# A change to a kernel

A Trainium2 kernel in raw Bass. Each change is traced through the code before it is run; then its result is given, and at the end why.

## The inputs

From the reference program:

~~~python
D_MODEL = 1024
BATCH = 1
SEQ = 512
DEPTH = 2
DEC_BATCH = 8
DEC_SEQ = 1
PAST_LEN = 2048
PAGE_SIZE = 128
EPS = 1e-6
N_SUB = 3
MACARON_W = 0.5
D_FF = 2816
HG_HEADS = 8
HG_KEY = 128
HG_VAL = 128
HG_WIDTH = HG_HEADS * HG_VAL
HG_CHUNK = 64
SSM_HEADS = 16
SSM_HEAD_DIM = 64
SSM_INNER = SSM_HEADS * SSM_HEAD_DIM
SSM_GROUPS = 4
SSM_STATE = 128
SSM_CONV = 4
SSM_CONV_CH = SSM_INNER + 2 * SSM_GROUPS * SSM_STATE
SSM_CHUNK = 64
AB_SIZES = (HG_HEADS * HG_KEY, HG_HEADS * HG_KEY, HG_WIDTH, HG_WIDTH, SSM_INNER, SSM_CONV_CH, SSM_HEADS)
AB_IN = sum(AB_SIZES)
AB_OUT = HG_WIDTH + SSM_INNER
MLA_HEADS = 16
MLA_Q_RANK = 512
MLA_KV_RANK = 256
MLA_NOPE = 128
MLA_ROPE = 64
MLA_V = 128
MLA_SCALE = (MLA_NOPE + MLA_ROPE) ** -0.5
ROPE_THETA = 10000.0
Q_BLOCK = 128
kernel_name = "hgrn2_ssd_mla_macaron_adaln_step"
F32 = jnp.float32
~~~

The reference program's inputs, by name, type and shape:

~~~text
x_prompt: float32 [1, 512, 1024]
x_sample: float32 [8, 1, 1024]
c_prompt: float32 [1, 1024]
c_sample: float32 [8, 1024]
state_hgrn: float32 [8, 8, 128, 128]
state_ssm: float32 [8, 16, 128, 64]
state_conv: float32 [8, 3, 2048]
cache_ckv: float32 [160, 128, 256]
cache_kpe: float32 [160, 128, 64]
page_table: int32 [8, 16]
ada_w: float32 [2, 1024, 9216]
ada_b: float32 [2, 9216]
norm_pre: float32 [2, 3, 1024]
norm_post: float32 [2, 3, 1024]
ffn_wg: float32 [2, 2, 1024, 2816]
ffn_wu: float32 [2, 2, 1024, 2816]
ffn_wd: float32 [2, 2, 2816, 1024]
w_in_ab: float32 [1024, 7184]
w_out_ab: float32 [2048, 1024]
hg_lb_logits: float32 [3, 1024]
hg_norm: float32 [1024]
ssm_conv_w: float32 [4, 2048]
ssm_conv_b: float32 [2048]
ssm_dt_bias: float32 [16]
ssm_a_log: float32 [16]
ssm_d: float32 [16]
ssm_norm: float32 [1024]
mla_w_dq: float32 [1024, 512]
mla_g_q: float32 [512]
mla_w_uq: float32 [512, 3072]
mla_w_dkv: float32 [1024, 320]
mla_g_kv: float32 [256]
mla_w_uk: float32 [256, 16, 128]
mla_w_uv: float32 [256, 16, 128]
mla_w_o: float32 [2048, 1024]
~~~

## The kernel

This version passes the check below. Parts that the changes do not touch are left out, as marked.

~~~python
from contextlib import ExitStack
import numpy as np
import concourse.bass as bass
from concourse import mybir
F32 = mybir.dt.float32
F32R = mybir.dt.float32r
BF16 = mybir.dt.bfloat16
I32 = mybir.dt.int32
ALU = mybir.AluOpType
ACT = mybir.ActivationFunctionType
AX_X = mybir.AxisListType.X
P = 128
D = 1024
DC = D // P
NP_ = 512
NB = 8
T = NP_ + NB
HT = T // 2
# ... lines 19 to 22 left out
CH = 128
NCH = NP_ // CH
LEVELS = (64, 32, 16, 8, 4, 2, 1)
HG = 8
SG_ = 4
GH = 4
HD = 64
MH = 16
RC = 2
ROPE = 64
# ... lines 33 to 35 left out
QR_ = 32
# ... lines 37 to 40 left out
_COLS = {}
_WIDTH = []
# ... lines 43 to 48 left out
        _COLS[_name] = (_table, _at, _at + _n)
        _at += _n
    _WIDTH.append(_at)
def constants():
# ... lines 53 to 69 left out
    half = ROPE // 2
# ... lines 71 to 76 left out
    perm[(r // ROPE) * ROPE + (r + half) % ROPE, r] = 1
    put("perm", perm)
    put("fold", (r[:, None] % QR_ == r[None, :] % QR_).astype(np.float32))
# ... lines 80 to 87 stand in the diff
FFN0_DONE, HGRN_DONE, FFN3_DONE = 2, 3, 8
WS = 24
LOADS = {}
# ... lines 91 to 117 left out
def build_program(nc, A, O):
    ctx = ExitStack()
    with ctx:
        def sb(name, shape, dt=F32):
            return ctx.enter_context(nc.sbuf_tensor(name, shape, dt))
        def shared(name, width, *layouts):
            seen = []
            for layout in layouts:
                with ExitStack() as inner:
                    seen.append([inner.enter_context(nc.sbuf_tensor(n, shape, dt)) for n, shape, dt in layout])
            return [sb(name, [P, width])] + seen
        def sem(name):
            return ctx.enter_context(nc.semaphore(name))
# ... lines 131 to 138 stand in the diff
        MOD = sb("modulation", [P, NMOD, NSEQ])
        AM = sb("pre_scale", [P, DC, NSEQ])
        GM = sb("post_scale", [P, DC, NSEQ])
        CS = sb("silu_c", [P, DC, QR_])
        W = sb("weight_ring", [P, 2, WS * P])
        AD, (GWH, GWB) = shared("ada_chunks", 3 * DC * P,
                                [("hgrn_w_hi", [P, 2, DC * P], F32R), ("hgrn_w_bf", [P, 2, DC * P], BF16)])
# ... lines 146 to 148 left out
        HGRN_END = 18304
        PARTS, (WH, WB, WL_, SILU), (CT2, MSK) = shared(
# ... lines 151 to 164 stand in the diff
            table, a0, a1 = _COLS[name]
            return (CT, CT2)[table][0:rows, a0:a1]
        IDENT, ONES = const("ident"), const("ones")
        class Arena:
            def __init__(self, t, start=0):
                self.t, self.at = t, start
            def take(self, *shape, rows=P):
                n = int(np.prod(shape))
                ap = self.t[0:rows, self.at:self.at + n]
                self.at += n
                assert self.at <= self.t.shape[1], self.at
                if len(shape) == 1:
                    return ap
                names = "abcd"[:len(shape)]
                return ap.rearrange(f"p ({' '.join(names)}) -> p {' '.join(names)}",
                                    **{k: v for k, v in zip(names, shape)})
        NORMED = Arena(BIG).take(DC, T)
        ar = Arena(MST)
# ... lines 183 to 185 left out
        ar = Arena(BIG)
        OC = ar.take(16, T)
# ... lines 188 to 193 left out
        QS, KK, FG, GS = ar.take(T), ar.take(T), ar.take(T), ar.take(T)
# ... lines 195 to 199 left out
        QI = ar.take(NP_)
# ... lines 201 to 206 stand in the diff
        assert ar.at <= HGRN_END - 2 * NB * P
        yar = Arena(Y.rearrange("p a b -> p (a b)"))
        DL = yar.take(len(LEVELS), NP_)
# ... lines 210 to 212 left out
        ar = Arena(BIG, mix0)
# ... lines 214 to 218 left out
        DTW = ar.take(DC, 16)
# ... lines 220 to 224 left out
        DTS = ar.take(16, rows=NB)
        DTG = ar.take(NCH, GH)
# ... lines 227 to 238 stand in the diff
        CBM = ar.take(NCH, P)
# ... lines 240 to 247 stand in the diff
        CEX = yar.take(GH, NP_)
        SUU = CV[:, 0:2, :]
        ar = Arena(BIG, mix0)
# ... lines 251 to 262 left out
        QR = ar.take(T)
        SQL = ar.take(2, T)
        ar = Arena(BIG, mla0)
# ... lines 266 to 289 left out
        HEAD_W = 8 * P
# ... lines 291 to 306 left out
        w_free = sem("w_free")
        ada_arrived = sem("ada_arrived")
        mod_ready = sem("mod_ready")
        mod_sums = sem("mod_sums")
# ... lines 311 to 320 left out
        w_hi_ready = sem("w_hi_ready")
        w_bf_ready = sem("w_bf_ready")
        w_rest_ready = sem("w_rest_ready")
        part_done = sem("part_done")
# ... lines 325 to 352 left out
        h_ptk = sem("h_ptk")
        h_att = sem("h_att")
# ... lines 355 to 362 left out
        g_in = sem("g_in")
# ... lines 364 to 370 stand in the diff
        g_z = sem("g_z")
# ... lines 372 to 446 left out
        def fencer(eng):
            state = [0]
            def fence():
                state[0] += 1
                eng.drain().then_inc(stage_done, 1)
                eng.wait_ge(stage_done, 3 * state[0])
            return fence
        def pair(bank, cols=HT, rows=P):
            return PS[0:rows, bank:bank + 2, 0:cols]
        def two(ap):
            return ap.rearrange("p (a b) -> p a b", a=2)
        def apart(eng):
            eng.sem_inc(wait_passed, 1)
        def w_ready(pe, base, i, jj):
            slot = (base + jj) % 2
            pe.wait_ge(w_arrived[slot], i * 16 + 16 * ((base + jj) // 2 + 1))
            return slot
        GROUPS = {}
        n_groups = 0
        for s in range(6):
            for stage, loads, tiles_ in ((("up", s), FC, 2 * DC), (("down", s), DC, 2 * DC if s % 3 == 1 else FC)):
# ... lines 468 to 473 stand in the diff
        FFN_OF = {0: 0, 2: 1, 3: 2, 5: 3}
        NORM_OF = {0: 0, 1: 1, 2: 2, 3: 3, 5: 4}
        FORGET, QUERY, GATE, VALUE = range(4)
# ... lines 477 to 482 stand in the diff
        def per_load(stage):
            return -(-GROUPS[stage][2] // DC)
# ... lines 485 to 509 left out
        XBANK, ZBANK = (4, 2, 0, 6), (2, 0)
        @block.sync
        def _(sp):
# ... lines 513 to 519 left out
            def load(base, i, jj, tiles, src):
                slot = (base + jj) % 2
                sp.wait_ge(w_free, i * 2 + (base + jj + 1))
                sp.dma_start(W[:, slot, 0:tiles * P], src).then_inc(w_arrived[slot], 16)
# ... lines 524 to 528 left out
            def down(s, src, tiles, first):
                base = LOADS["down", s]
                def weights(i, jj):
                    load(base, i, jj, tiles, src[i * 2 + (first + jj)])
                def ada(i, jj):
# ... lines 534 to 542 stand in the diff
                        weights(i, jj)
                        ada(i, jj)
            with sp.Fori(0, NMOD // 6) as i:
# ... lines 546 to 596 left out
        def _(pool):
# ... lines 598 to 651 left out
        def _(pe):
            fence = fencer(pe)
            pe.sem_inc(w_free, 2)
            def product(bank, weights, moving, rows=P):
                n = len(weights)
                for k in range(n):
                    for hf in range(2):
                        last = pe.matmul(PS[0:rows, bank + hf, 0:HT], weights[k], moving[k][:, hf * HT:(hf + 1) * HT],
                                         start=(k == 0), stop=(k == n - 1))
                return last
            def tiles(slot, first, n):
                return [W[:, slot, (first + k) * P:(first + k + 1) * P] for k in range(n)]
# ... lines 664 to 668 left out
            def one_tile(bank, buf, k, chunk, hi, bf, rest, start, stop, weights=None):
                w_hi, w_bf, w_rest = weights or (WH, WB, WL_)
                for w, x in ((w_hi, hi), (w_bf, rest), (w_rest, bf)):
                    for hf in range(2):
                        last = pe.matmul(PS[:, bank + hf, 0:HT], w[:, buf, k * P:(k + 1) * P],
# ... lines 674 to 686 stand in the diff
                    for k in range(n):
                        for hf in range(2):
                            last = pe.matmul(PS[:, bank + hf, 0:HT], w[:, buf, k * P:(k + 1) * P],
                                             x[:, first + k, hf * HT:(hf + 1) * HT],
                                             start=start and w is w_hi and k == 0,
                                             stop=stop and w is w_rest and k == n - 1)
                return last
            def rows_of(buf, n):
                return [buf[:, k, :] for k in range(n)]
# ... lines 696 to 724 left out
            def ffn_up(s, f):
# ... lines 726 to 728 left out
                def first_step():
                    g, buf = group(("up", s), 0, 0, 0)
# ... lines 731 to 740 left out
                def step(i, jj):
                    pe.wait_ge(gu_taken, i * 2 + (f * FC + jj + 1))
                    for j in range(2):
                        g, buf = group(("up", s), i, jj, j)
# ... lines 745 to 751 left out
            def down(s):
# ... lines 753 to 760 left out
                def step(i, jj, before=None, after_up=False):
# ... lines 762 to 767 left out
                    for j in range(groups):
                        g, buf = group(stage, i, jj, j)
# ... lines 770 to 775 left out
                        if before:
                            pe.wait_ge(w_bf_ready, g + 1)
                            pe.wait_ge(w_rest_ready, g + 1)
                            product_by_tile(2 * jj, buf, tiles_in(stage, j), j * DC, *parts, j == 0, j == groups - 1,
                                            lambda k: before(j * DC + k)).then_inc(part_done, 1)
                        else:
                            product_by_pass(g, 2 * jj, buf, tiles_in(stage, j), j * DC, *parts, j == 0,
                                            j == groups - 1).then_inc(part_done, 1)
# ... lines 784 to 787 left out
                with pe.Fori(1, DC // 2) as i:
# ... lines 789 to 803 stand in the diff
                                    (GWH, GWB, GWL), between).then_inc(part_done, 1)
                def head(h, more):
# ... lines 806 to 811 left out
                    pe.transpose(PS[0:NB, 7, 0:P], VF[:, NP_:T], IDENT).then_inc(h_vt, 1)
# ... lines 813 to 818 left out
                    for c in range(NCH):
                        last = pe.transpose(PS[:, 4, c * P:(c + 1) * P], KD[:, c * CH:(c + 1) * CH], IDENT)
                    last.then_inc(h_kt, 1)
                    for n in range(1 + len(LEVELS)):
# ... lines 823 to 832 stand in the diff
                            for c in range(NCH):
# ... lines 834 to 839 left out
                    pe.wait_ge(h_att, h + 1)
                    pe.wait_ge(h_s, h + 1)
                    for c in range(NCH):
                        cc = slice(c * CH, (c + 1) * CH)
# ... lines 844 to 852 left out
                    def sums():
# ... lines 854 to 859 left out
                def first_projections():
                    for c in (FORGET, QUERY):
                        pe.wait_ge(w_bf_ready, hgrn_group(0, c) + 1)
                        pe.wait_ge(w_rest_ready, hgrn_group(0, c) + 1)
                    for k in range(DC):
                        pe.wait_ge(bf_ready, NORM_OF[1] * DC + k + 1)
                        pe.wait_ge(rest_ready, NORM_OF[1] * DC + k + 1)
                        for c, bank in ((FORGET, 2), (QUERY, 0)):
                            last = one_tile(bank, c % 2, k, k, GHH, GHB, GHL, k == 0, k == DC - 1, (GWH, GWB, GWL))
                            if k == DC - 1:
                                last.then_inc(part_done, 1)
                first_projections()
                pe.wait_ge(vec_in, 64)
                with pe.Fori(0, HG - 1) as h:
                    head(h, True)
# ... lines 875 to 885 stand in the diff
                    pe.transpose(PS[:, 7, c * 16:(c + 1) * 16], LA[:, c * CH:(c + 1) * CH], IDENT[0:16, 0:16])
# ... lines 887 to 900 stand in the diff
                        for x in range(2):
                            pe.transpose(PS[:, 4 + c // 2, (c % 2) * 256 + x * P:(c % 2) * 256 + (x + 1) * P],
                                         CV[:, x, c * CH:(c + 1) * CH], IDENT)
# ... lines 904 to 911 left out
                    pe.wait_ge(g_z, g * 2 + 2)
# ... lines 913 to 916 left out
                    for c in range(NCH):
                        cc = slice(c * CH, (c + 1) * CH)
                        last = pe.matmul(PS[:, 6, cc], CV[:, 2, cc], CV[:, 3, cc], start=True, stop=True)
# ... lines 920 to 927 stand in the diff
                                         XW[:, c].rearrange("p a b -> p (a b)"), start=True, stop=True)
# ... lines 929 to 936 left out
                    for j in range(GH):
                        lo = (j % 2) * HD
                        for c in range(NCH):
                            cc = slice(c * CH, (c + 1) * CH)
# ... lines 941 to 952 left out
                    def sums():
# ... lines 954 to 960 stand in the diff
                    group_of_heads(g, True)
                group_of_heads(SG_ - 1, False)
                fence()
            def mla():
# ... lines 965 to 991 left out
                def queries(i, jj):
# ... lines 993 to 1010 left out
                def key_piece(n, hh):
# ... lines 1012 to 1014 left out
                    for k in range(RC):
                        first = (LOADS["heads"] + n) % 2 * HEAD_W + (hh * 2 + k) * P
# ... lines 1017 to 1054 left out
                def page_scores(i, jj):
                    pe.wait_ge(b_q, i * 2 + (jj + 1))
                    pe.wait_ge(k_in[jj], i * (16 * NPAGE) + 16 * NPAGE)
                    for quarter in range(4):
                        for part in range(4):
                            for q in range(QUARTERS):
# ... lines 1061 to 1065 left out
                                else:
                                    half = part - RC
# ... lines 1068 to 1162 left out
        def _(act):
            fence = fencer(act)
# ... lines 1165 to 1170 left out
            def pre_norm(s):
                ffn = s % 3 != 1
                bf = HB if ffn else GHB
                for c in range(DC):
# ... lines 1175 to 1179 left out
                        act.wait_ge(x_ready, (s - 1) * DC + c + 1)
# ... lines 1181 to 1187 stand in the diff
                                   scale=AM[:, c, 0:1]).then_inc(hid_ready, 1)
                    if s in NORM_OF:
                        act.drain()
                        act.activation(bf[:, c, :], dst[:, c, :], ACT.Copy).then_inc(bf_ready, 1)
# ... lines 1192 to 1195 left out
            def cut_group(g, buf, src, n, hi, bf):
                act.wait_ge(part_done, g + 1)
                act.activation(hi[:, buf, 0:n], src, ACT.Copy).then_inc(w_hi_ready, 1)
                act.activation(bf[:, buf, 0:n], src, ACT.Copy).then_inc(w_bf_ready, 1)
            def cut_of(stage):
                base = LOADS[stage]
                def cut(i, jj, j):
# ... lines 1203 to 1205 left out
                    g, buf = group(stage, i, jj, j)
                    n = tiles_in(stage, j) * P
                    src = W[:, slot, j * DC * P:j * DC * P + n]
# ... lines 1209 to 1215 left out
            def down(s):
                stage, mixer = ("down", s), s % 3 == 1
                def finish(i, jj):
# ... lines 1219 to 1221 left out
                    act.activation(two(squares), pair(2 * jj), ACT.Square).then_inc(y_taken, 1)
                if mixer:
                    for c in range(2 * DC):
                        if c % DC == 0:
                            cut_of(stage)(0, 0, c // DC)
                        if c % 2:
                            act.activation(OCH[:, c, :], OC[:, c, :], ACT.Copy).then_inc(oc_hi, 1)
                        act.activation(OCB[:, c, :], OC[:, c, :], ACT.Copy).then_inc(oc_bf, 1)
                staggered(act, stage, cut_of(stage), finish)
                fence()
            def hgrn_cut(h, c, ahead=0):
# ... lines 1233 to 1238 stand in the diff
                    act.wait_ge(part_done, hgrn_group(h, c) + 3)
                act.wait_ge(lb_exp, 1)
                act.activation(LB, LB, ACT.Exp).then_inc(lb_exp, 1)
                def forget_exp(h, ahead=0):
                    act.wait_ge(part_done, hgrn_group(h, FORGET) + (4 * ahead + 3))
                    act.activation(two(E2), pair(2), ACT.Exp, scale=-1.0).then_inc(h_exp, 1)
                def forget_log(h, ahead=0):
                    act.wait_ge(h_f, h + (ahead + 1))
# ... lines 1247 to 1250 left out
                def head(h, more):
# ... lines 1252 to 1257 left out
                    for n in range(len(LEVELS)):
                        act.wait_ge(h_d, h * 9 + (3 + n))
                        act.activation(DL[:, n, :], DL[:, n, :], ACT.Exp).then_inc(h_ex, 1)
                    projected(h, QUERY)
                    act.activation(two(QS), pair(0), ACT.Silu).then_inc(h_exp, 1)
                    projected(h, GATE)
                    act.activation(two(GS), pair(4), ACT.Silu).then_inc(h_exp, 1)
                    projected(h, VALUE)
                    act.activation(two(VF), pair(6), ACT.Copy).then_inc(h_vf, 1)
                    act.wait_ge(h_vt, h + 1)
                    act.activation(VV.rearrange("p a b -> p (a b)"), PS[:, 6, :], ACT.Copy)
                    act.activation(VS, PS[0:NB, 7, 0:P], ACT.Copy).then_inc(h_v, 1)
# ... lines 1270 to 1275 stand in the diff
                        both_tables()
# ... lines 1277 to 1291 left out
            def ssm():
# ... lines 1293 to 1297 left out
                act.wait_ge(d_pe, 2)
# ... lines 1299 to 1321 stand in the diff
                    act.activation(EA.rearrange("p a b -> p (a b)"), PS[:, 7, 256:256 + GH * NB], ACT.Exp)
# ... lines 1323 to 1328 stand in the diff
                                   ACT.Exp).then_inc(g_wle, 1)
# ... lines 1330 to 1335 stand in the diff
                        act.activation(SUU[:, x, :], EV[:, x, :], ACT.Square)
# ... lines 1337 to 1342 stand in the diff
                    act.wait_ge(m_proj, c + 1)
                    if c % 2:
                        act.sem_inc(w_free, 1)
                    act.activation(two(CQ[:, c, :]), pair(2 * c), ACT.Copy)
                    act.activation(two(Y[:, 4 + c, :]), pair(2 * c), ACT.Square).then_inc(m_copy, 1)
                for c in range(RC):
                    act.wait_ge(m_proj, 5 + c)
                    act.activation(two(CKV[:, c, :]), pair(2 * c + 2), ACT.Copy)
                    act.activation(two(SQL[:, c, :]), pair(2 * c + 2), ACT.Square).then_inc(m_copy, 1)
                act.wait_ge(m_proj, 7)
                act.sem_inc(w_free, 1)
                act.activation(two(QR), pair(6), ACT.Copy).then_inc(m_copy, 1)
# ... lines 1355 to 1363 left out
                with act.Fori(0, MH // 4) as i:
                    for jj in range(2):
                        n = i * 2 + jj
                        for c in range(3):
# ... lines 1368 to 1370 left out
                            dst = QR if c == 1 else OC[:, i * 4 + (jj * 2 + c // 2), :]
# ... lines 1372 to 1456 left out
        def _(dve):
            fence = fencer(dve)
# ... lines 1459 to 1469 left out
            def bcast(ap, axis, n):
                ap = ap.unsqueeze(axis)
                shape = list(ap.shape)
                shape[axis] = n
                return ap.to_broadcast(shape)
# ... lines 1475 to 1498 left out
            def cut_of(stage):
                base = LOADS[stage]
                def cut(i, jj, j):
                    slot = (base + jj) % 2
                    g, buf = group(stage, i, jj, j)
# ... lines 1504 to 1507 left out
                    if j == per_load(stage) - 1:
                        dve.drain()
                        dve.wait_ge(w_bf_ready, g + 1)
                        dve.sem_inc(w_free, 1)
                return cut
            def pre_norm(s):
                ffn = s % 3 != 1
# ... lines 1515 to 1521 left out
                        cut_of(("up", s))(0, 0, j)
# ... lines 1523 to 1529 stand in the diff
                tt(dst[:, :, NP_:T], dst[:, :, NP_:T], AM[:, :, 1:NSEQ], ALU.mult)
# ... lines 1531 to 1533 left out
                def scaled(c):
                    tt(dst[:, c, 0:NP_], X[:, c, 0:NP_], R[:, 0:NP_], ALU.mult).then_inc(xr_ready, 1)
                if s in NORM_OF:
                    hi, rest = (HH, HL) if ffn else (GHH, GHL)
# ... lines 1538 to 1573 left out
            def down(s):
# ... lines 1575 to 1583 left out
                if s % 3 == 1:
                    for c in range(2 * DC):
# ... lines 1586 to 1592 left out
                        tt(OCL[:, c, :], OC[:, c, :], OCH[:, c, :].bitcast(F32), ALU.subtract).then_inc(oc_rest, 1)
                staggered(dve, stage, cut_of(stage), finish, begin)
                dve.sem_inc(acc_ready, 1)
                fence()
            def sigmoid(e):
                ts(e, e, 1.0, None, ALU.add)
# ... lines 1599 to 1604 stand in the diff
                    .then_inc(w_rest_ready, 1)
                if c in (QUERY, VALUE):
                    dve.drain()
                    dve.wait_ge(w_bf_ready, hgrn_group(h, c) + (4 * ahead + 1))
# ... lines 1609 to 1614 stand in the diff
                tt(LMX, LMX, LB[:, 2, :], ALU.max)
                dve.drain()
                tt(LB, LB, bcast(LMX, 1, 3), ALU.subtract).then_inc(lb_exp, 1)
# ... lines 1618 to 1643 left out
                def head(h, more):
# ... lines 1645 to 1660 left out
                    tt(KD, KD, KK[:, 0:NP_], ALU.mult).then_inc(h_kd, 1)
# ... lines 1662 to 1667 left out
                        tt(d[:, :, 0, :], d[:, :, 0, :], k[:, :, 0, :], ALU.mult).then_inc(h_qk, 1)
# ... lines 1669 to 1686 stand in the diff
                    for b in range(2):
# ... lines 1688 to 1712 left out
            def ssm():
# ... lines 1714 to 1727 left out
                dve.drain().then_inc(d_step, 1)
# ... lines 1729 to 1737 stand in the diff
                    dve.tensor_copy(DTG, DTT[:, :, bass.ds(g * GH, GH)])
                    dve.tensor_copy(BTG, BT[:, :, bass.ds(g * GH, GH)])
# ... lines 1740 to 1743 left out
                    for c in range(4):
                        dve.wait_ge(g_raw, g * 4 + (c + 1))
                        ts(CV[:, c, :], XR[:, c, :], CWG[:, c, 3:4], CWG[:, c, 4:5], ALU.mult, ALU.add)
                        for tap in range(3):
                            dve.drain()
                            d = 3 - tap
                            stt(CV[:, c, d:NP_], XR[:, c, 0:NP_ - d], CWG[:, c, tap:tap + 1], CV[:, c, d:NP_],
# ... lines 1751 to 1756 stand in the diff
                        tt(XD[:, 2 * x:2 * x + 2], PS[:, 4 + x, :].rearrange("p (a b c) -> p a b c", a=2, b=GH),
                           bcast(DTG[:, 2 * x:2 * x + 2, :], 3, HD), ALU.mult)
# ... lines 1759 to 1764 stand in the diff
                    last_b = PS[:, 0:GH, CH - 1:NP_:CH]
# ... lines 1766 to 1768 left out
                    for j in range(GH):
                        for c in range(NCH):
                            cc = slice(c * CH, (c + 1) * CH)
# ... lines 1772 to 1777 stand in the diff
                    dve.drain().then_inc(g_xw, 1)
                    for j in range(GH):
# ... lines 1780 to 1786 left out
                    for c in range(1, NCH):
# ... lines 1788 to 1790 left out
                        tt(SS[:, c], SS[:, c], u[c], ALU.add)
                    dve.drain().then_inc(g_s, 1)
# ... lines 1793 to 1798 stand in the diff
                            CV[:, 2, NP_ + b:NP_ + b + 1], SM0[:, b].rearrange("p a b -> p (a b)"), ALU.mult, ALU.add)
# ... lines 1800 to 1808 left out
                    dve.wait_ge(g_r, g + 1)
# ... lines 1810 to 1815 stand in the diff
                dve.wait_ge(m_root, 1)
# ... lines 1817 to 1863 left out
                def queries(b):
# ... lines 1865 to 1970 left out
    cc = _tiled(w[:, 6656:7168], DC, SG_)
# ... lines 1972 to 2043 left out
~~~

## The check

Each version is built for the chip and then run in the instruction-level simulator with its race detector on. The run must end, and the outputs must be finite and agree with the reference within bounds. A version can fail by a data race, a semaphore race, a deadlock, NaN or inf, wrong values, a read of memory that it has not written, or a refusal by the build. The simulator fills memory that was never written with NaN and refuses most reads of bytes that still belong to an earlier tile. The race detector takes semaphore waits and drains, with what follows from them, as order. Queue order serves between TensorE's matmuls and transposes, except in the row-tile case below; on another engine it does not order a compute instruction's write after an earlier compute instruction's read, whatever the distance. It also counts as data races, when nothing orders them, two engines on one PSUM bank and 32-partition quadrant, reads included; two matmuls from different row tiles of one tiling mode into one bank and quadrant; and two Pool instructions in which different Q7 cores both read or both write the same 16 partitions, the cores being counted from each operand's start partition. A wait on an engine's compute instruction covers its earlier compute instructions. Most reads of SBUF or PSUM bytes last written under another tensor's name are refused, padding included.

## Change 1, to the kernel above

~~~diff
--- before.py
+++ after.py
@@ -80,8 +80,8 @@
     own = np.full((QR_, NB, NB), NEG)
     own[:, np.arange(NB), np.arange(NB)] = 0
     put("own", own)
-    masks = np.zeros((P, len(LEVELS), P), np.int32)
-    s, u = r[:, None], r[None, :]
+    masks = np.zeros((P, len(LEVELS), QR_), np.int32)
+    s, u = r[:, None], r[:, None] // QR_ * QR_ + r[None, 0:QR_]
     for n, m in enumerate(LEVELS):
         masks[:, n] = (s // (2 * m) == u // (2 * m)) & ((s // m) % 2 == 0) & ((u // m) % 2 == 1)
     return tables[0], tables[1], masks
@@ -131,8 +131,10 @@
         PS = ctx.enter_context(nc.psum_tensor("PS", [P, 8, 512], F32))
         CT = sb("consts", [P, _WIDTH[0]])
         X = sb("residual", [P, DC, T])
-        H, (HB, HL), (OCL,) = shared("hidden", DC * T, [("hid_bf", [P, DC, T], BF16), ("hid_rest", [P, DC, T], BF16)],
-                                    [("heads_rest", [P, 2 * DC, T], BF16)])
+        H, (HB, HL), (OCL,), (GHH,) = shared("hidden", DC * T,
+                                             [("hid_bf", [P, DC, T], BF16), ("hid_rest", [P, DC, T], BF16)],
+                                             [("heads_rest", [P, 2 * DC, T], BF16)],
+                                             [("mixer_in_hi", [P, DC, T], F32R)])
         Y, (HH,) = shared("sub_out", DC * T, [("hid_hi", [P, DC, T], F32R)])
         H, Y = (t[:, :].rearrange("p (a b) -> p a b", a=DC) for t in (H, Y))
         R = sb("inv_rms", [P, T])
@@ -151,14 +153,14 @@
             "weight_parts", _WIDTH[1] + len(LEVELS) * P,
             [("w_hi", [P, 2, DC * P], F32R), ("w_bf", [P, 2, DC * P], BF16), ("w_rest", [P, 2, DC * P], BF16),
              ("gate", [P, 2, T], F32)],
-            [("mixer_consts", [P, _WIDTH[1]], F32), ("level_masks", [P, len(LEVELS), P], I32)])
-        BIG, (GH_, GB, GL, MST), (_, OCH, OCB, SQ), (_, GHH, _, GHB, GHL, GWL) = shared(
+            [("mixer_consts", [P, _WIDTH[1]], F32), ("level_masks", [P, len(LEVELS), QR_], I32)])
+        BIG, (GH_, GB, GL, MST), (_, OCH, OCB, SQ), (_, MIX_IN, _, GHB, GHL, GWL) = shared(
             "arena", 23600,
             [("gu_hi", [P, FC, T], F32R), ("gu_bf", [P, FC, T], BF16), ("gu_rest", [P, FC, T], BF16),
              ("mod_space", [P, 3 * P + 2 * DC * NSEQ], F32)],
             [("heads", [P, 2 * DC, T], F32), ("heads_hi", [P, 2 * DC, T], F32R), ("heads_bf", [P, 2 * DC, T], BF16),
              ("squares", [P, 2, T], F32)],
-            [("hgrn_heads", [P, DC, T], F32), ("hgrn_in_hi", [P, DC, T], F32R),
+            [("hgrn_heads", [P, DC, T], F32), ("mixer_in", [P, DC, T], F32),
              ("hgrn_space", [P, HGRN_END - 2 * DC * T], F32), ("hgrn_in_bf", [P, DC, T], BF16),
              ("hgrn_in_rest", [P, DC, T], BF16), ("hgrn_w_rest", [P, 2, DC * P], BF16)])
         def const(name, rows=P):
@@ -201,6 +203,7 @@
         VV = ar.take(NCH, P)
         VS = ar.take(P, rows=NB)
         AT = ar.take(NCH, P)
+        AB = Arena(PARTS, _WIDTH[1] + len(LEVELS) * QR_).take(NCH, QR_)
         ST = ar.take(NCH, P)
         SQO = ar.take(T)
         VF = SQO
@@ -227,12 +230,12 @@
         BTG = ar.take(NCH, GH)
         DTSG = ar.take(GH, rows=NB)
         SELG = ar.take(GH, P, rows=16)
-        XR = ar.take(4, T)
+        XR = Arena(PARTS, _COLS["neg"][1]).take(4, T)
         DTV, DTE = XR[0:16, 0, :], XR[0:16, 1, :]
         CV = ar.take(4, T)
         STC = ar.take(4, 3, NB)
         GZ = ar.take(2, T)
-        XD = ar.take(NCH, GH, HD)
+        XD = Arena(BIG, 14 * T).take(NCH, GH, HD)
         XW = ar.take(NCH, GH, HD)
         XDS = ar.take(GH * HD, rows=NB)
         BTK = ar.take(NCH, P)
@@ -240,8 +243,9 @@
         WL = ar.take(GH, NCH)
         EL = ar.take(GH, NCH)
         EA = ar.take(GH, NB)
-        SS = ar.take(NCH, GH, HD)
+        SS = XW
         EV = ar.take(4, T)
+        assert ar.at <= HGRN_END
         SEG = EV[:, :, 0:NP_]
         yar = Arena(Y.rearrange("p a b -> p (a b)"))
         SM0 = yar.take(NB, GH, HD)
@@ -364,7 +368,6 @@
         d_step = sem("d_step")
         d_act = sem("d_act")
         d_pe = sem("d_pe")
-        g_proj = sem("g_proj")
         g_raw = sem("g_raw")
         g_conv = sem("g_conv")
         g_x = sem("g_x")
@@ -468,6 +471,8 @@
                 if stage == ("up", 1):
                     GROUPS["hgrn"] = (n_groups, 2 * HG, 2 * DC)
                     n_groups += 4 * HG
+                    GROUPS["ssm"] = (n_groups, 2 * SG_, 3 * DC)
+                    n_groups += 6 * SG_
                 if s % 3 != 1 or stage[0] == "down":
                     GROUPS[stage] = (n_groups, loads, tiles_)
                     n_groups += loads * -(-tiles_ // DC)
@@ -477,6 +482,10 @@
         HG_TILES = ((0, DC), (0, 0), (1, DC), (1, 0))
         def hgrn_group(h, c):
             return h * 4 + (GROUPS["hgrn"][0] + c)
+        def ssm_group(g, c):
+            return g * 6 + (GROUPS["ssm"][0] + c)
+        def ssm_weights(c):
+            return W[:, (LOADS["ssm"] + c // 3) % 2, c % 3 * DC * P:(c % 3 + 1) * DC * P]
         def hgrn_weights(c):
             load, first = HG_TILES[c]
             return W[:, (LOADS["hgrn"] + load) % 2, first * P:(first + DC) * P]
@@ -534,9 +543,15 @@
                     if s < 5:
                         sp.wait_ge(mod_sums, i * 2 + ((s + 1) * 8 + jj + 1))
                         sp.dma_start(AD[:, :], A["ada_w"][i * 2 + ((s + 1) * 8 + jj)]).then_inc(ada_arrived, 16)
-                ada(0, 0)
-                weights(0, 0)
-                weights(0, 1)
+                if s == 1:
+                    weights(0, 0)
+                    weights(0, 1)
+                    sp.wait_ge(part_done, ssm_group(SG_ - 1, 5) + 3)
+                    ada(0, 0)
+                else:
+                    ada(0, 0)
+                    weights(0, 0)
+                    weights(0, 1)
                 ada(0, 1)
                 with sp.Fori(1, DC // 2) as i:
                     for jj in range(2):
@@ -674,13 +689,14 @@
                                          x[:, chunk, hf * HT:(hf + 1) * HT],
                                          start=start and w is w_hi, stop=stop and w is w_rest)
                 return last
-            def product_by_pass(g, bank, buf, n, first, hi, bf, rest, start, stop, weights=None, between=None):
+            def product_by_pass(g, bank, buf, n, first, hi, bf, rest, start, stop, weights=None, between=None,
+                                late=False):
                 w_hi, w_bf, w_rest = weights or (WH, WB, WL_)
                 pe.wait_ge(w_hi_ready, g + 1)
                 for w, x in ((w_hi, hi), (w_bf, rest), (w_rest, bf)):
+                    if between and w is (w_rest if late else w_bf):
+                        between()
                     if w is w_bf:
-                        if between:
-                            between()
                         pe.wait_ge(w_bf_ready, g + 1)
                     if w is w_rest:
                         pe.wait_ge(w_rest_ready, g + 1)
@@ -789,15 +805,6 @@
                     for jj in range(2):
                         step(i, jj)
                 fence()
-            def split_product(bank, weights, between):
-                half = DC // 2
-                for k in range(DC):
-                    if k == half:
-                        between()
-                    for hf in range(2):
-                        last = pe.matmul(PS[:, bank + hf, 0:HT], weights[k], H[:, k, hf * HT:(hf + 1) * HT],
-                                         start=(k == 0), stop=(k == DC - 1))
-                return last
             def hgrn():
                 def project(h, c, bank, between=None):
                     product_by_pass(hgrn_group(h, c), bank, c % 2, DC, 0, GHH, GHB, GHL, True, True,
@@ -823,10 +830,15 @@
                         if n >= 1:
                             pe.wait_ge(h_qk, h * 7 + n)
                         pe.wait_ge(h_ptk, h * 8 + (n + 1))
+                        lhs, rhs = (KK, QS) if n == 0 else (DL[:, n - 1, :], DL[:, n - 1, :])
+                        m = LEVELS[n - 1] if n in (1, 2) else QR_
                         for c in range(NCH):
-                            cc = slice(c * CH, (c + 1) * CH)
-                            lhs, rhs = (KK[:, cc], QS[:, cc]) if n == 0 else (DL[:, n - 1, cc], DL[:, n - 1, cc])
-                            last = pe.matmul(PS[:, n % 2, cc], lhs, rhs, start=True, stop=True)
+                            for at in range(0, CH, 2 * m if n in (1, 2) else m):
+                                keys = c * CH + at
+                                queries = keys + m if n in (1, 2) else keys
+                                col = queries if n in (1, 2) else c * QR_
+                                last = pe.matmul(PS[at:at + m, n % 2, col:col + m], lhs[:, keys:keys + m],
+                                                 rhs[:, queries:queries + m], start=True, stop=True)
                         last.then_inc(h_p, 1)
                         if n == 0:
                             pe.wait_ge(h_kdt, h + 1)
@@ -875,11 +887,13 @@
                 head(HG - 1, False)
                 fence()
             def ssm():
-                slot = w_ready(pe, LOADS["ssm"], 0, 0)
-                product(XBANK[0], tiles(slot, 0, DC), rows_of(H, DC)).then_inc(g_proj, 1)
+                def project(g, c, bank, between=None):
+                    product_by_pass(ssm_group(g, c), bank, c % 2, DC, 0, GHH, GHB, GHL, True, True,
+                                    (GWH, GWB, GWL), between, True).then_inc(part_done, 1)
+                project(0, 0, XBANK[0])
                 pe.wait_ge(g_in, 80)
-                product(0, [DTW[:, k, :] for k in range(DC)], rows_of(H, DC), rows=16).then_inc(d_pe, 1)
-                product(XBANK[1], tiles(slot, DC, DC), rows_of(H, DC)).then_inc(g_proj, 1)
+                product(0, [DTW[:, k, :] for k in range(DC)], rows_of(MIX_IN, DC), rows=16).then_inc(d_pe, 1)
+                project(0, 1, XBANK[1])
                 pe.wait_ge(d_step, 4)
                 for c in range(NCH):
                     pe.transpose(PS[:, 6, c * 16:(c + 1) * 16], DT[:, c * CH:(c + 1) * CH], IDENT[0:16, 0:16])
@@ -887,14 +901,12 @@
                 pe.transpose(PS[0:NB, 7, NCH * 16:(NCH + 1) * 16], DT[:, NP_:T], IDENT[0:16, 0:16]).then_inc(d_pe, 1)
                 fence()
                 def group_of_heads(g, more):
-                    slot = LOADS["ssm"] % 2
                     pe.wait_ge(g_done, g + 1)
-                    product(XBANK[2], tiles(slot, 2 * DC, DC), rows_of(H, DC)).then_inc(g_proj, 1)
-                    slot = w_ready(pe, LOADS["ssm"], g, 1)
-                    product(XBANK[3], tiles(slot, 0, DC), rows_of(H, DC)).then_inc(g_proj, 1)
+                    project(g, 2, XBANK[2])
+                    project(g, 3, XBANK[3])
                     for c in range(2):
                         pe.wait_ge(g_raw, g * 4 + (c + 2))
-                        product(ZBANK[c], tiles(slot, (c + 1) * DC, DC), rows_of(H, DC)).then_inc(g_proj, 1)
+                        project(g, 4 + c, ZBANK[c])
                     pe.wait_ge(g_x, g + 1)
                     pe.wait_ge(g_raw, g * 4 + 4)
                     for c in range(NCH):
@@ -920,8 +932,7 @@
                     last.then_inc(g_cb, 1)
                     if more:
                         pe.wait_ge(g_xd, g + 1)
-                        slot = w_ready(pe, LOADS["ssm"], g, 2)
-                        product(XBANK[0], tiles(slot, 0, DC), rows_of(H, DC)).then_inc(g_proj, 1)
+                        project(g + 1, 0, XBANK[0])
                     pe.wait_ge(g_xw, g + 1)
                     for c in range(NCH):
                         last = pe.matmul(PS[:, 6 + c // 2, (c % 2) * 256:(c % 2 + 1) * 256], BTK[:, c, :],
@@ -954,7 +965,7 @@
                         pe.wait_ge(g_sq, g + 1)
                         product(0, [ONES] * 2, rows_of(SUU, 2)).then_inc(g_ss, 1)
                     if more:
-                        split_product(XBANK[1], tiles(slot, DC, DC), sums).then_inc(g_proj, 1)
+                        project(g + 1, 1, XBANK[1], sums)
                     else:
                         sums()
                 with pe.Fori(0, SG_ - 1) as g:
@@ -1181,7 +1192,7 @@
                     act.activation(Y[:, c, :], X[:, c, :], ACT.Square).then_inc(pre_sq, 1)
                 act.wait_ge(sums_ready, 2 * s + 1)
                 inv_rms(root_ready, D)
-                dst = NORMED if ffn else H
+                dst = NORMED if ffn else MIX_IN if s == 1 else H
                 for c in range(DC):
                     act.wait_ge(xr_ready, s * DC + c + 1)
                     act.activation(dst[:, c, 0:NP_], dst[:, c, 0:NP_], ACT.Identity, bias=MOD[:, c, 0:1],
@@ -1233,6 +1244,10 @@
                 if c in (FORGET, GATE):
                     w_ready(act, LOADS["hgrn"], h, 2 * ahead + HG_TILES[c][0])
                 cut_group(hgrn_group(h, c) + 4 * ahead, c % 2, hgrn_weights(c), DC * P, GWH, GWB)
+            def ssm_cut(g, c, ahead=0):
+                if c % 3 == 0:
+                    w_ready(act, LOADS["ssm"], g, 2 * ahead + c // 3)
+                cut_group(ssm_group(g, c) + 6 * ahead, c % 2, ssm_weights(c), DC * P, GWH, GWB)
             def hgrn():
                 cut = hgrn_cut
                 def projected(h, c):
@@ -1270,6 +1285,9 @@
                     if more:
                         cut(h, FORGET, 1)
                         cut(h, QUERY, 1)
+                    else:
+                        ssm_cut(0, 0)
+                        ssm_cut(0, 1)
                     act.wait_ge(h_kt, h + 1)
                     act.activation(KDT.rearrange("p a b -> p (a b)"), PS[:, 4, :], ACT.Copy).then_inc(h_kdt, 1)
                     if more:
@@ -1299,23 +1317,26 @@
                 act.activation(DTT.rearrange("p a b -> p (a b)"), PS[:, 6, 0:NCH * 16], ACT.Copy)
                 act.activation(BT.rearrange("p a b -> p (a b)"), PS[:, 7, 0:NCH * 16], ACT.Copy)
                 act.activation(DTS, PS[0:NB, 7, NCH * 16:(NCH + 1) * 16], ACT.Copy)
-                fence()
-                with act.Fori(0, SG_) as g:
+                ssm_cut(0, 2)
+                fence()
+                def projected(g, c):
+                    act.wait_ge(part_done, ssm_group(g, c) + 3)
+                def group_of_heads(g, more):
                     act.wait_ge(st_ok, g + 1)
                     for c in range(4):
-                        act.wait_ge(g_proj, g * 6 + (c + 1))
-                        if c == 2:
-                            act.sem_inc(w_free, 1)
+                        projected(g, c)
                         act.activation(two(XR[:, c, :]), pair(XBANK[c]), ACT.Copy).then_inc(g_raw, 1)
-                    for z in range(2):
-                        act.wait_ge(g_proj, g * 6 + (5 + z))
-                        if z == 1:
-                            act.sem_inc(w_free, 1)
-                        act.activation(two(GZ[:, z, :]), pair(ZBANK[z]), ACT.Silu).then_inc(g_z, 1)
-                        if z == 0:
-                            act.wait_ge(g_conv, g + 1)
-                            act.activation(CV.rearrange("p a b -> p (a b)"), CV.rearrange("p a b -> p (a b)"),
-                                           ACT.Silu).then_inc(g_x, 1)
+                        if c:
+                            ssm_cut(g, c + 2)
+                    projected(g, 4)
+                    act.activation(two(GZ[:, 0, :]), pair(ZBANK[0]), ACT.Silu).then_inc(g_z, 1)
+                    act.wait_ge(g_conv, g + 1)
+                    act.activation(CV.rearrange("p a b -> p (a b)"), CV.rearrange("p a b -> p (a b)"),
+                                   ACT.Silu).then_inc(g_x, 1)
+                    if more:
+                        ssm_cut(g, 0, 1)
+                    projected(g, 5)
+                    act.activation(two(GZ[:, 1, :]), pair(ZBANK[1]), ACT.Silu).then_inc(g_z, 1)
                     act.wait_ge(g_tr, g + 1)
                     act.activation(BTK.rearrange("p a b -> p (a b)"), PS[:, 6, :], ACT.Copy).then_inc(g_btk, 1)
                     act.wait_ge(g_xd, g + 1)
@@ -1323,6 +1344,8 @@
                     act.wait_ge(g_bc, g + 1)
                     for j in range(GH):
                         act.activation(CEX[:, j, :], PS[:, j, :], ACT.Exp).then_inc(g_bcx, 1)
+                    if more:
+                        ssm_cut(g, 1, 1)
                     act.wait_ge(g_wl, g + 1)
                     act.activation(WL.rearrange("p a b -> p (a b)"), WL.rearrange("p a b -> p (a b)"), ACT.Exp)
                     act.activation(EL.rearrange("p a b -> p (a b)"), EL.rearrange("p a b -> p (a b)"),
@@ -1330,6 +1353,8 @@
                     for j in range(GH):
                         act.wait_ge(g_seg, g * 4 + (j + 1))
                         act.activation(SEG[:, j, :], SEG[:, j, :], ACT.Exp).then_inc(g_sege, 1)
+                    if more:
+                        ssm_cut(g, 2, 1)
                     both_tables()
                     act.wait_ge(g_yv, g + 1)
                     for x in range(2):
@@ -1337,6 +1362,9 @@
                     act.drain().then_inc(g_sq, 1)
                     act.wait_ge(g_ss, g + 1)
                     inv_rms(g_r, 2 * P)
+                with act.Fori(0, SG_ - 1) as g:
+                    group_of_heads(g, True)
+                group_of_heads(SG_ - 1, False)
                 fence()
             def mla():
                 for c in range(4):
@@ -1523,7 +1551,7 @@
                 if s == 1:
                     for c in (FORGET, QUERY):
                         hgrn_cut(0, c)
-                dst = NORMED if ffn else H
+                dst = NORMED if ffn else MIX_IN if s == 1 else H
                 dve.wait_ge(root_ready, 2 * s + 1)
                 tt(dst[:, :, NP_:T], X[:, :, NP_:T], bcast(R[:, NP_:T], 1, DC), ALU.mult)
                 dve.drain()
@@ -1599,6 +1627,14 @@
                 dve.drain()
                 dve.reciprocal(e, e)
                 dve.drain()
+            def ssm_cut(g, c, ahead=0):
+                dve.wait_ge(w_hi_ready, ssm_group(g, c) + (6 * ahead + 1))
+                tt(GWL[:, c % 2, :], ssm_weights(c), GWH[:, c % 2, :].bitcast(F32), ALU.subtract)\
+                    .then_inc(w_rest_ready, 1)
+                if c % 3 == 2:
+                    dve.drain()
+                    dve.wait_ge(w_bf_ready, ssm_group(g, c) + (6 * ahead + 1))
+                    dve.sem_inc(w_free, 1)
             def hgrn_cut(h, c, ahead=0):
                 dve.wait_ge(w_hi_ready, hgrn_group(h, c) + (4 * ahead + 1))
                 tt(GWL[:, c % 2, :], hgrn_weights(c), GWH[:, c % 2, :].bitcast(F32), ALU.subtract)\
@@ -1609,6 +1645,7 @@
                     dve.sem_inc(w_free, 1)
             def hgrn():
                 cut = hgrn_cut
+                dve.memset(AT, 0.0)
                 dve.wait_ge(vec_in, 64)
                 tt(LMX, LB[:, 0, :], LB[:, 1, :], ALU.max)
                 dve.drain()
@@ -1669,18 +1706,29 @@
                     if more:
                         cut(h, FORGET, 1)
                         cut(h, QUERY, 1)
-                    ident = bcast(IDENT, 1, NCH)
+                    else:
+                        ssm_cut(0, 0)
+                        ssm_cut(0, 1)
                     for n in range(1 + len(LEVELS)):
                         dve.wait_ge(h_p, h * 8 + (n + 1))
-                        src = PS[:, n % 2, :].rearrange("p (a b) -> p a b", a=NCH)
+                        if n in (1, 2):
+                            m = LEVELS[n - 1]
+                            for at in range(0, CH, 2 * m):
+                                last = dve.tensor_copy(
+                                    AT[at:at + m, :, at + m:at + 2 * m],
+                                    PS[at:at + m, n % 2, :].rearrange("p (a b) -> p a b", a=NCH)[:, :, at + m:at + 2 * m])
+                            last.then_inc(h_ptk, 1)
+                            continue
+                        src = PS[:, n % 2, 0:NCH * QR_].rearrange("p (a b) -> p a b", a=NCH)
                         if n == 0:
-                            tt(AT, src, ident, ALU.mult).then_inc(h_ptk, 1)
-                            dve.drain()
+                            tt(AB, src, bcast(const("fold")[:, 0:QR_], 1, NCH), ALU.mult).then_inc(h_ptk, 1)
                         else:
                             apart(dve)
-                            dve.copy_predicated(AT, bcast(MSK[:, n - 1, :], 1, NCH), src).then_inc(h_ptk, 1)
-                            dve.drain()
-                    dve.sem_inc(h_att, 1)
+                            dve.copy_predicated(AB, bcast(MSK[:, n - 1, :], 1, NCH), src).then_inc(h_ptk, 1)
+                        dve.drain()
+                    for at in range(0, CH, QR_):
+                        dve.tensor_copy(AT[at:at + QR_, :, at:at + QR_], AB[at:at + QR_])
+                    dve.drain().then_inc(h_att, 1)
                     dve.wait_ge(s_loaded, h * 16 + 16)
                     dve.wait_ge(h_vb, h + 1)
                     tt(S0, S0, bcast(FG[:, NP_:T], 2, P), ALU.mult)
@@ -1729,9 +1777,10 @@
                 dve.tensor_tensor_scan(LA[:, 0:NP_], const("reset", 16), DTV[:, 0:NP_], 0.0, ALU.mult, ALU.add)
                 dve.tensor_copy(LA[:, NP_:T], DTV[:, NP_:T])
                 dve.drain().then_inc(d_step, 1)
+                ssm_cut(0, 2)
                 fence()
                 dve.sem_inc(g_done, 1)
-                with dve.Fori(0, SG_) as g:
+                def group_of_heads(g, more):
                     dve.tensor_copy(CWG, CW[:, g])
                     dve.tensor_copy(DSN[:, 0:2], DSK[:, g])
                     dve.tensor_copy(DSN[:, 2:4], SNW[:, g])
@@ -1751,6 +1800,8 @@
                                 ALU.mult, ALU.add)
                             stt(CV[:, c, NP_:T], STC[:, c, tap, :], CWG[:, c, tap:tap + 1], CV[:, c, NP_:T],
                                 ALU.mult, ALU.add)
+                        if c < 3:
+                            ssm_cut(g, c + 3)
                     dve.drain().then_inc(g_conv, 1)
                     dve.wait_ge(g_tr, g + 1)
                     for x in range(2):
@@ -1759,6 +1810,8 @@
                     tt(XDS.rearrange("p (a b) -> p a b", a=GH), PS[0:NB, 7, 0:GH * HD].rearrange("p (a b) -> p a b", a=GH),
                        bcast(DTSG, 2, HD), ALU.mult)
                     dve.drain().then_inc(g_xd, 1)
+                    if more:
+                        ssm_cut(g, 0, 1)
                     dve.wait_ge(g_cb, g + 1)
                     tt(CBM, PS[:, 6, :].rearrange("p (a b) -> p a b", a=NCH), bcast(const("causal"), 1, NCH), ALU.mult)
                     dve.wait_ge(g_bcx, g * 4 + 4)
@@ -1772,6 +1825,8 @@
                             last = ts(SEG[:, j, cc], PS[:, j, cc], BTG[:, c, j:j + 1], 0.0, ALU.subtract, ALU.min)
                         last.then_inc(g_seg, 1)
                     dve.drain().then_inc(g_bcfree, 1)
+                    if more:
+                        ssm_cut(g, 1, 1)
                     dve.wait_ge(g_wle, g + 1)
                     for c in range(NCH):
                         tt(XW[:, c], XD[:, c], bcast(WL[:, :, c], 2, HD), ALU.mult)
@@ -1793,6 +1848,8 @@
                     for j in range(GH):
                         tt(SM0[:, :, j, :], SM0[:, :, j, :], bcast(EA[:, j, :], 2, HD), ALU.mult)
                     dve.drain().then_inc(g_uu, 1)
+                    if more:
+                        ssm_cut(g, 2, 1)
                     dve.wait_ge(g_xb, g + 1)
                     for b in range(NB):
                         stt(SM0[:, b].rearrange("p a b -> p (a b)"), PS[:, b // 2, (b % 2) * 256:(b % 2 + 1) * 256],
@@ -1810,6 +1867,9 @@
                     for x in range(2):
                         stt(OC[:, g * 2 + (HG + x), :], EV[:, x, :], DSN[:, 2 + x:3 + x], R[:, :], ALU.mult, ALU.mult)
                     dve.drain().then_inc(g_done, 1)
+                with dve.Fori(0, SG_ - 1) as g:
+                    group_of_heads(g, True)
+                group_of_heads(SG_ - 1, False)
                 dve.wait_ge(st_ok, SG_ + 1)
                 fence()
             def mla():
~~~

### Trace

1. Inventory, in diff order.
   - Masks shrink to `[P,7,32]`.
   - `GHH` moves onto `H`'s bytes, and `MIX_IN` (F32) takes its old arena bytes.
   - `AB` sits in `PARTS` after the masks. `XR` moves to `PARTS` from the start of "neg", `XD` to BIG word 14*T, and `SS` becomes `XW`. An assert on `HGRN_END` is added.
   - `g_proj` goes; 24 "ssm" groups join the cut pipeline.
   - The first `ada` of `down(1)` comes later, with a wait.
   - `product_by_pass` gains `late`, and `split_product` goes.
   - HGRN score matmuls become blocks, and DVE builds `AT` from copies plus `AB`.
   - ACT and DVE gain `ssm_cut`, and the SSM loops peel their last trip.

2. Block geometry.
   - n=1, m=64: `range(0,128,128)` gives at=0. Keys are c*128..+63, queries c*128+64..+127, output `PS[0:64,1,c*128+64:c*128+128]`. DVE copies exactly those rows and columns.
   - n=2, m=32: at=0 and 64, rows 0:32 and 64:96, columns 32:64 and 96:128 of each chunk. These match too.
   - Otherwise at=0,32,64,96 and col=c*32. Row p and column j mean key p and query p//32*32+j.
   - The new mask's u is that same query. `fold[:,0:32]` is 1 where p%32==j, the diagonal.
   - Levels 16..1 are n=3..7, and `MSK[:, n-1]` selects them. All strictly upper pairs are covered once.

3. Are the untouched parts of `AT` defined? `dve.memset(AT, 0.0)` runs once in `hgrn`, and heads rewrite only upper and diagonal blocks. `AT` has its own `take`, so the lower blocks stay zero through eight heads. DVE is also the only printed writer.

4. PSUM rules for the blocks. Each matmul has K=128, so there is one row tile. Outputs start at 0, 32, 64 or 96 and stay in one bank. `start=True` clears bits, not data, and nothing accumulates across these matmuls, so earlier columns survive (the Trainium skill, PSUM). DVE reads only written columns, never the stale remainder.

5. Handshake counts. PE raises `h_p` once per n, eight per head. DVE raises `h_ptk` once per n, including before `continue`: with two copies at n=2, only `last` increments and it covers the first. The skipped `apart` touches only `wait_passed`, whose consumer is not printed.
   - `AB` updates are each followed by a drain before the next read.
   - `dve.drain().then_inc(h_att, 1)` follows the last copies, so PE sees all of `AT`.
   - Rewriting `AT` at head h+1 follows that head's `h_p`, which covers PE's earlier reads of the old `AT`.

6. `AB` space: it starts at `_WIDTH[1]+224` and takes 128 words, below the tail of 896. The mask tensor ends where it begins. It is written under "weight_parts" and read under that name.

7. `MIX_IN` and `GHH`. `pre_norm(1)` writes `MIX_IN`; the cut into `GHH` is partly unprinted, but uses `dst` and `hi`. The DT product reads `rows_of(MIX_IN, DC)`, both operands F32. `MIX_IN` covers words 4160..8319, that is `OC` chunks 8..15. HGRN fills chunks 0..7; SSM writes 8.. only after the fence following that product. `OCL` overwrites `GHH` in `down(1)`, after SSM's fence.

8. `XD` is words 7280..8303, inside `OC` chunks 14 and 15. Those are written only at g=3, after `g_r`, when y is already in `EV`. At g=0..2 the chunks written are 8..13. No overlap is live.

9. Does `SS = XW` lose data? PE reads `XW` for the chunk states into banks 6 and 7. `SS` is built from `u`, which is that product, so `XW` is consumed first if the `u` wait precedes the first `SS` write. That wait is in lines left out; the printed additions use `u[c]`. The next group's `XW` comes after `g_raw`, itself after `st_ok`.

10. `XR` on `PARTS`: HGRN's masks and `AB` are dead after its fence. Which constants lie from "neg" on is not printed, nor is whether SSM reads them. `down(1)` rewrites `PARTS` only after DVE's `st_ok` wait and the fence.

11. Cut numbering. After group k, `part_done` is k+3 (the `projected` waits agree). `cut_group` waits k+1 for group k, meaning group k-2 is finished and its buffer free.
    - The last head cuts (0,0) and (0,1) after GATE and VALUE are projected.
    - (0,2) is cut in `ssm` after (0,0).
    - ACT's loop cuts 3, 4, 5 after projections 1, 2, 3, then (g+1,0), (g+1,1), (g+1,2). The buffers alternate 1,0,1,0,1,0.
    - DVE follows the same order, so every increment keeps its group number.

12. Can the loop cycle at g=0?
    - PE (0,2) has all its parts. PE (0,3) needs DVE's cut after conv 0, which needs `g_raw` 1 and ACT's cut after projection 1: both are available.
    - DVE's cut 4 after conv 1 needs ACT past projection 2. Cut 5 needs ACT past projection 3.
    - PE (0,4) and (0,5) then run. ACT's cut (1,0) waits for (0,4), already waited on.
    - DVE's rest of (1,0) follows `g_xd`, PE's own wait.
    - (1,1): ACT cuts it before `g_wl`, DVE after `g_bcfree`. PE's hi and bf passes precede `sums`.
    - (1,2): ACT waits for (1,0), issued earlier by PE; DVE cuts after `g_uu`, before `g_xb`.
    - g=1 repeats this with +6. g=3 has `more` False and ends on (3,5). No cycle appears.

13. Weight ring. Each load holds three projections, `c//3` picks it, and DVE raises `w_free` at c%3==2 after draining its rest read and waiting for ACT's bf copy: eight increments for eight loads. The removed ACT `sem_inc`s numbered the same. ACT's `w_ready` with jj=2 asks for one more arrival on the same slot. Whether SP reaches SSM load 0 before the last head's tail lies in lines left out.

14. `late` placement: hi pass, bf pass, `sums` into banks 0 and 1, then rest, with the open accumulation in banks 2 and 3. `first_mm` clears only its own bank, so the partial sum survives.

15. `AD` overlays `GWH` and `GWB`. SP waits `ssm_group(SG_ - 1, 5) + 3`, the last projection's completion, before `ada(0, 0)`. PE has then read both, and ACT's writes came before. The two weight loads ahead of it need only `w_free`, which SSM supplies.

16. Space above `mix0`: the named large takes (`CV`, `GZ`, `XW`, `EV`, `BTK`, `CBM`, `XDS`, `STC`) come to 7600 words. The other takes are partly unprinted, so the total cannot be formed.

17. Weighing. No printed line yields a fault. The riskiest accesses are the first `SS` write over `XW`, leaning on the `u` wait, and `XR` over `PARTS`. For the new blocks, the memset and `dve.drain().then_inc(h_att, 1)` close the matter. The forecast is a pass, with residual doubt on the unprinted constant order and SP load order.

Verdict before the run: it passes the check (chance of passing: 75 in 100).

### Result

The version passed the check. It also gave the right result on a Trainium2 chip.

## Why change 1 passed

A near version failed with a data race:

~~~text
RaceCondition: Single-core race (core 0)
WRITE(ada_chunks) without proper synchronization with prior op READ(hgrn_w_hi) which is PE instruction #7049, but this WRITE is only synchronized with PE instructions through #7047. The current op is SDMA packets on HWDGE queue of SP (qSPDynamicHW) engines 0,1,2,3,4,5,6,7,8,9,10,11,12,13,14,15 (#77 on engine 0).
Prior Instruction I-4145 :  PE Matmult out=[dt.float32@PS_set+1536:[[4096, 128], [1, 260]]] in=[dt.float32r@mixer_in_hi_set+260:[[4160, 128], [1, 260]], dt.float32r@hgrn_w_hi_set:[[2048, 128], [1, 128]]] start_tensor_calc=True stop_tensor_calc=False tile_size=(128, 128) tile_position=(0, 0) 
[cut]
~~~

From that version to this one:

~~~diff
--- before.py
+++ after.py
@@ -544,7 +544,13 @@
                         sp.wait_ge(mod_sums, i * 2 + ((s + 1) * 8 + jj + 1))
                         sp.dma_start(AD[:, :], A["ada_w"][i * 2 + ((s + 1) * 8 + jj)]).then_inc(ada_arrived, 16)
-                ada(0, 0)
-                weights(0, 0)
-                weights(0, 1)
+                if s == 1:
+                    weights(0, 0)
+                    weights(0, 1)
+                    sp.wait_ge(part_done, ssm_group(SG_ - 1, 5) + 3)
+                    ada(0, 0)
+                else:
+                    ada(0, 0)
+                    weights(0, 0)
+                    weights(0, 1)
                 ada(0, 1)
                 with sp.Fori(1, DC // 2) as i:
~~~

`AD` and `GWH`/`GWB` are tensors over the same `ada_chunks` bytes. The change keeps `GWH` and `GWB` in use through all of SSM, so the first `ada` load of `down(1)` could overwrite weights that TensorE still reads. Its other wait, on `mod_sums`, says nothing about SSM.

The line that keeps it right is `sp.wait_ge(part_done, ssm_group(SG_ - 1, 5) + 3)`. `part_done` reaches k+3 when group k's last matmul completes, so this covers the final SSM projection and every TensorE instruction before it. That projection also waited for `w_hi_ready`, `w_bf_ready` and `w_rest_ready`, which orders the ACT writes and the DVE read.

The near version ran `ada(0, 0)` first, without that wait. Its message names the pair: the SP queue's write to `ada_chunks` against matmul #7049 reading `hgrn_w_hi`, with order only through #7047. The output offset 1536 is bank 3, and the weight offset 0 is buffer 0. Among SSM projections that fits c=4 on `ZBANK[0]`. The message does not name the group. If the SSM loads use `load` in order, the last one waits for the `w_free` raised at the cut of (2,5), which orders TensorE only through (2,3); that suggests g=2, with (2,4) as the first read left unordered.

Putting both `weights` calls first delays the DMA further, but they wait only on `w_free`, raised by DVE after the cuts, not after TensorE's reads. The deciding rule is the checker's: semaphore waits and drains make order. The aliasing comes from the code.

The trace in hindsight. The forecast was right. Step 15 decided it: it named the overlay, quoted the new wait and noted that it stands for the last projection's completion. Steps 9, 10, 13 and 16 rested partly on left-out lines: the wait before the first `SS` write, the constants from "neg" on, SP's load order and the space total. The pass shows that the build found room and that the checker found no race, bad read or deadlock in those places; the chip run gave right values. It does not show which hidden line supplies each order.

To carry over. When a change lengthens the life of a buffer that shares bytes with a DMA destination, find the first DMA write after it and check that its wait covers the last matmul reading the buffer; a weight-slot release raised after the cut does not.
